# A change to a kernel

A Trainium2 kernel in raw Bass. Each change is traced through the code before it is run; then its result is given, and at the end why.

## The inputs

From the reference program:

~~~python
D_MODEL = 1024
BATCH = 1
SEQ = 128
DEPTH = 2
DEC_BATCH = 1
DEC_SEQ = 512
PAST_LEN = 128
GRID_W = 64
D_SSM = 1024
HEAD_DIM_SSM = 64
N_HEADS_SSM = D_SSM // HEAD_DIM_SSM
N_GROUPS_SSM = 4
D_STATE = 128
D_CONV = 5
SSD_CHUNK = 128
CONV_DIM = D_SSM + 2 * N_GROUPS_SSM * D_STATE
D_GMLP = 1024
N_GROUPS_GMLP = 8
GMLP_GROUP_DIM = D_GMLP // N_GROUPS_GMLP
GMLP_CHUNK = 128
IN_SIZES = (CONV_DIM, D_SSM, 2 * N_HEADS_SSM, D_GMLP, D_GMLP, D_GMLP, D_MODEL, D_MODEL)
D_IN = CONV_DIM + D_SSM + 2 * N_HEADS_SSM + 3 * D_GMLP + 2 * D_MODEL
EPS = 1e-6
kernel_name = 'hybrid_ssd_gmlp_diffusion_step'
_drawn_inputs = setup_inputs
def setup_inputs(seed: int = 0) -> dict:
    key = jax.random.key(seed)
    ks = jax.random.split(key, 24)
    nrm = jax.random.normal
    f32 = jnp.float32
    dt_lo = CONV_DIM + D_SSM
    dt_hi = dt_lo + 2 * N_HEADS_SSM
    w_in = nrm(ks[5], (DEPTH, D_MODEL, D_IN), f32) * D_MODEL ** -0.5
    w_in = w_in.at[:, :, dt_lo:dt_hi].multiply(0.1)
    dt_init = jnp.exp(jax.random.uniform(ks[8], (DEPTH, 2, N_HEADS_SSM), f32,
                                         np.log(1e-3), np.log(1e-1)))
    dt_bias = dt_init + jnp.log(-jnp.expm1(-dt_init))
    return {
        'x_prompt': nrm(ks[0], (BATCH, SEQ, D_MODEL), f32),
        'x_sample': nrm(ks[1], (DEC_BATCH, DEC_SEQ, D_MODEL), f32),
        'state_ssm': 0.5 * nrm(ks[2], (DEC_BATCH, DEPTH, 2, N_HEADS_SSM, HEAD_DIM_SSM, D_STATE), f32),
        'c': nrm(ks[3], (DEC_BATCH, D_MODEL), f32),
        'c_ctx': nrm(ks[4], (D_MODEL,), f32),
        'w_ada': nrm(ks[6], (DEPTH, D_MODEL, 3 * D_MODEL), f32) * 0.5 * D_MODEL ** -0.5,
        'b_ada': 0.01 * nrm(ks[7], (DEPTH, 3 * D_MODEL), f32),
        'norm_w': 1.0 + 0.1 * nrm(ks[9], (DEPTH, D_MODEL), f32),
        'w_in': w_in,
        'conv_w': nrm(ks[10], (DEPTH, D_CONV, CONV_DIM), f32) * D_CONV ** -0.5,
        'conv_b': 0.01 * nrm(ks[11], (DEPTH, CONV_DIM), f32),
        'dt_bias': dt_bias,
        'a_log': jnp.log(jax.random.uniform(ks[12], (DEPTH, 2, N_HEADS_SSM), f32, 1.0, 16.0)),
        'd_skip': 1.0 + 0.1 * nrm(ks[13], (DEPTH, N_HEADS_SSM), f32),
        'ssm_norm_w': 1.0 + 0.1 * nrm(ks[14], (DEPTH, D_SSM), f32),
        'w_out_m': nrm(ks[15], (DEPTH, D_SSM, D_MODEL), f32) * D_SSM ** -0.5,
        'sgu_ln_w': 1.0 + 0.1 * nrm(ks[16], (DEPTH, D_GMLP), f32),
        'sgu_ln_b': 0.1 * nrm(ks[17], (DEPTH, D_GMLP), f32),
        'w_sp': nrm(ks[18], (DEPTH, N_GROUPS_GMLP, GMLP_CHUNK, GMLP_CHUNK), f32) * GMLP_CHUNK ** -0.5,
        'b_sp': 1.0 + 0.1 * nrm(ks[19], (DEPTH, N_GROUPS_GMLP, GMLP_CHUNK), f32),
        'w_out_g': nrm(ks[20], (DEPTH, D_GMLP, D_MODEL), f32) * D_GMLP ** -0.5,
        'w_out': nrm(ks[21], (DEPTH, D_MODEL, D_MODEL), f32) * D_MODEL ** -0.5,
        'final_norm_w': 1.0 + 0.1 * nrm(ks[22], (D_MODEL,), f32),
    }
def setup_inputs(seed=0):
    import zlib
    import numpy as np
    out = dict(_drawn_inputs(seed))
    spreads = {}
    factors = {'conv_b': 2.886,
     'd_skip': 12.576,
     'sgu_ln_w': 5.518,
     'sgu_ln_b': 4.897,
     'b_sp': 5.325,
     'ssm_norm_w': 2.768}
    for name, (base, spread) in spreads.items():
        noise = np.random.default_rng([zlib.crc32(name.encode()), seed]).standard_normal(out[name].shape)
        drawn = base * np.exp(spread * noise) if base else spread * noise
        out[name] = __import__('jax').numpy.asarray(drawn.astype(out[name].dtype))
    for name, factor in factors.items():
        out[name] = (out[name] * factor).astype(out[name].dtype)
    return out
~~~

## The kernel

This version passes the check below. Parts that the changes do not touch are left out, as marked.

~~~python
from contextlib import ExitStack
import concourse.bass as bass
from concourse import mybir
P = 128
DEPTH, DM = 2, 1024
KC = DM // P
CTX, LAT = 128, 512
TOK = CTX + LAT
HALF = TOK // 2
GW, GH = 64, LAT // 64
NCH = TOK // P
NH, HD, NG = 16, 64, 4
HPG = NH // NG
GC = HPG * HD
TAPS = 5
PAD = TAPS // 2
CW = CTX + PAD + LAT
LAT0 = CTX + PAD
RAW = CW + 2 * PAD
PITCH = (RAW + 7) // 8 * 8
NCONV = 16
EPS = 1e-6
NT = NCONV + 8 + 16 + 8 + 32 + 8
N_TILES = 1 + NT
LAST = ((0, 3), (3, 5))
LAST_KS = (((0, 1), (1, 3), (3, 5), (5, 6), (6, 8)), ((0, 1), (1, 3), (3, 5), (5, 7), (7, 8)))
V_AT = (3, 4, 6, 7, 13, 15, 17, 19)
VT = 4
VKS = KC // VT
CONV_AT = tuple(p for p in range(24) if p not in V_AT)
T_UZ, T_G, T_ZM, T_M, T_OUT = 24, 40, 56, 64, 80
GLM_AT = (T_M, T_M + 1) + tuple(T_M + 2 * j for j in range(2, 8))
OM_AT = (T_M + 2, T_M + 3) + tuple(T_M + 2 * j + 1 for j in range(2, 8))
RAWT = NRAW = 3
DTG = 4
WQ = 4
KS = [k + KC // 2 * half for k in range(KC // 2) for half in (0, 1)]
def accumulator_uses():
# ... lines 39 to 42 left out
    for L in range(DEPTH):
        for p in range(NT):
            t = L * NT + p
            if p in V_AT:
                if V_AT.index(p) % VT == 0:
                    first = t
# ... lines 49 to 53 left out
            if not any(V_AT[i] < p < V_AT[i + VT - 1] for i in range(0, len(V_AT), VT)):
                at = 1 - at
            if p == 0 and L > 0:
                take(("dt", L))
# ... lines 58 to 63 stand in the diff
    if p in V_AT:
        return 17 + V_AT.index(p)
    if p >= T_OUT or p < T_G:
# ... lines 67 to 76 left out
AXX = mybir.AxisListType.X
A_UNITS = [(c, g) for g in range(NG) for c in range(NCH)]
B_UNITS = [(c, g) for c in range(NCH) for g in range(NG)]
NU = len(A_UNITS)
# ... lines 81 to 118 left out
def order_dve():
    out = [(8 * (T_UZ + n + 1) + 1, "uz", n) for n in range(1, 16, 2)]
    out += [(8 * (T_G + 2 * j + 2) + 1, "og", j) for j in range(8)]
    out += [(8 * p + k - 1.5, "a", n) for n, (p, k) in enumerate(A_AT) if 7 <= n < NU]
    out += [(at, "bn", c) for c, at in enumerate(BN_AT)] + [(8 * 26 + 7.5, "var", 0), (8 * 27 + 5, "rv", 0),
# ... lines 124 to 129 stand in the diff
    return [(what, n) for at, what, n in sorted(out)]
class Chain:
    def __init__(self, eng, sem):
        self.eng, self.sem, self.n = eng, sem, 0
    def mark(self, ins):
        ins.then_inc(self.sem, 1)
        self.n += 1
        return self.n
    def wait(self, n=None):
        self.eng.wait_ge(self.sem, self.n if n is None else n)
    def link(self, ins):
        self.mark(ins)
        self.wait()
def build(nc, xT, wts, wada, cT, bada, normw, finalw, ssmw, convw, dtb, alog, dskip, lnw, lnb,
# ... lines 144 to 146 left out
    xs_dram = nc.dram_tensor("xs_dram", (KC, NCH, P, P), F32, kind="Internal").ap()
    bs_dram = nc.dram_tensor("bs_dram", (NG, NCH, P, P), F32, kind="Internal").ap()
    xf_dram = nc.dram_tensor("xf_dram", (P, KC, TOK), F32, kind="Internal").ap()
    ex_dram = nc.dram_tensor("ex_dram", (DEPTH, NG, 2, HPG, TOK), F32, kind="Internal").ap()
# ... lines 151 to 156 left out
    def place(name, shape, at, dt=F32):
        return nc.alloc_sbuf_tensor_at(name, shape, dt, offset=at)
    def new(name, shape, dt=F32):
        n = 4
        for s in shape[1:]:
# ... lines 162 to 197 stand in the diff
    xo = place("xo", [P, 2, PITCH], r_t + 20 * PITCH)
    scp = place("scp", [P, KC, 32], r_t + 20 * PITCH)
    dts = place("dts", [P, KC, 2, 32], r_t + 28 * PITCH)
# ... lines 201 to 218 left out
    c_buf = [place(f"c_buf{i}", [P, TOK], r_c + i * TOK * 4) for i in range(5)]
# ... lines 220 to 248 left out
    mods = new("mods", [P, DEPTH * 3, 2, KC])
# ... lines 250 to 270 left out
    X = [ctx.enter_context(nc.psum_tensor(f"X{i}", [P, 512], F32)) for i in range(4)]
    def sem(name):
        return ctx.enter_context(nc.semaphore(name))
    w_landed, w_half = [sem("w_landed0"), sem("w_landed1")], [sem("w_half0"), sem("w_half1")]
    w_split, tile_done, w_go = sem("w_split"), sem("tile_done"), sem("w_go")
# ... lines 276 to 297 left out
    bt_ready, xw_ready, s_mm, s_out = sem("bt_ready"), sem("xw_ready"), sem("s_mm"), sem("s_out")
    bs_stored, bs_in = [sem(f"bs_stored{g}") for g in range(NG)], [sem(f"bs_in{g}") for g in range(NG)]
# ... lines 300 to 303 left out
    zt_ready = sem("zt_ready")
    wsphi_ready, wsplo_ready = sem("wsphi_ready"), sem("wsplo_ready")
    pbb_mm, pbb_ready, sp_mm, sp_used = sem("pbb_mm"), sem("pbb_ready"), sem("sp_mm"), sem("sp_used")
    ya_ready, yghi_ready, yg_ready = sem("ya_ready"), sem("yghi_ready"), sem("yg_ready")
    y2_ready, ymhi_ready, ym_ready = sem("y2_ready"), sem("ymhi_ready"), sem("ym_ready")
    ry_ready, gt_ready, mg_ready, mhi_ready, mh_ready = sem("ry_ready"), sem("gt_ready"), sem("mg_ready"), sem("mhi_ready"), sem("mh_ready")
    amul_ready, rs_ready = sem("amul_ready"), sem("rs_ready")
    phi_ready, plo_ready, sh_ready = sem("phi_ready"), sem("plo_ready"), sem("sh_ready")
    dtrow_ready, raw_ready = sem("dtrow_ready"), sem("raw_ready")
# ... lines 313 to 318 stand in the diff
    fin_ready, mga_in, fw_ready = sem("fin_ready"), sem("mga_in"), sem("fw_ready")
    mga_out = [sem("mga_out0"), sem("mga_out1")]
# ... lines 321 to 330 left out
    def acc_of(t):
        return acc[ACC_USES[t][0]]
    def f(ap):
        return ap.bitcast(F32)
    def chunk_off(c):
        return 0 if c == 0 else LAT0 + P * (c - 1)
    def xcols(pair, c):
# ... lines 338 to 345 stand in the diff
        return buf[:, 0:TOK].rearrange("p (b n) -> p b n", b=2)
    def store_y(eng, n):
        part, (k0, k1) = [(part, ks) for part in range(len(LAST)) for ks in LAST_KS[part]][n]
        rows = slice(P * LAST[part][0], P * LAST[part][1])
        eng.dma_start(yT[:, k0:k1, rows], xr[:, k0:k1, rows]).then_inc(out_done, 16)
    block = ctx.enter_context(nc.Block())
    @block.sync
    def _(sp):
        def weight(t, slot):
            L, p = divmod(t, NT)
            at = L * (N_TILES) + weight_at(p)
            dst, src = w_st[:, slot, :], wts[at, :, :]
            if p in V_AT:
                n, part = VKS * P, V_AT.index(p) % VT
                dst = dst.rearrange("p (t n) -> p t n", t=VT)
                src = wts[at - part:at - part + VT, :, n * part:n * (part + 1)].rearrange("t p n -> p t n")
# ... lines 362 to 373 left out
        def b_gather(L, g):
# ... lines 375 to 378 left out
            src = bs_dram[g, :, :, :].rearrange("c (b f) (q t) -> q f (c b) t", f=32, t=32)
# ... lines 380 to 382 left out
        def x_gather(L, j):
# ... lines 384 to 388 left out
            src = xs_dram[j, :, :, :].rearrange("c (b f) (q t) -> q f (c b) t", f=32, t=32)
# ... lines 390 to 394 left out
        def load_consts():
            for dst, src in ((convw_sb, convw), (dtb_sb, dtb), (finalw_sb, finalw), (ssmw_sb, ssmw),
                             (dskip_sb, dskip), (lnw_sb, lnw)):
                dst = dst[0:32] if dst is dtb_sb else dst[:]
# ... lines 399 to 472 left out
        own = Chain(pool, s_pool)
# ... lines 474 to 519 left out
    def _(pe):
        mm = nc.tensor.matmul
# ... lines 522 to 525 left out
        def v_tile(t, part, ready=None, hooks=()):
# ... lines 527 to 535 left out
            for i in range(VKS):
                k = VKS * part + i
                pe.wait_ge(w_split, WQ * t + 3 + i)
                if ready is not None:
                    for r in ready[0:2]:
                        pe.wait_ge(r, 8 * ready[2] + k + 1)
                for c, out in outs:
# ... lines 543 to 553 left out
                    step += 1
                    if step == VKS * NCH:
                        last.then_inc(tile_done, 1)
# ... lines 557 to 566 stand in the diff
                    if at == n + 1:
                        hook()
        def split_in(t, k):
            pe.wait_ge(w_split, WQ * t + k % WQ + 1 if t > 1 else FIRST_SPLIT[t][k // 2])
        def chunk(t, k, hi, lo, ready=None, more=0):
            a, s, cols = acc_of(t), t % 2, slice(k * P, (k + 1) * P)
            split_in(t, k)
            for n, (w, x) in enumerate(((w_hi, hi), (w_lo, hi), (w_hi, lo))):
                if ready is not None and n != 1:
                    pe.wait_ge(ready[n // 2], 8 * ready[2] + k + 1)
                for hf in range(2):
                    n1 = HALF + hf * more
                    last = mm(a[:, hf, 0:n1], w[:, s, cols], x[:, k, hf * HALF:hf * HALF + n1],
                              start=(k == 0 and n == 0), stop=(k == KC - 1 and n == 2))
            return last
# ... lines 582 to 603 left out
        def opening():
            ready = (phi_ready, plo_ready, 0)
# ... lines 606 to 644 left out
        def first_mm(n, ks=range(KC)):
# ... lines 646 to 823 left out
        keep_pace(2)
        first_tp(0)
# ... lines 826 to 832 stand in the diff
                                "sp": lambda: spatial(L, n), "b": lambda: b_burst(L, n)}[what]()
            def within(p):
                return [(k, stand(what, n)) for k, what, n in stands(p)]
# ... lines 836 to 838 left out
            else:
                pe.wait_ge(sh_ready, 2 * (L + 1))
                tile(T0, p_hi, p_lo, ready=(phi_ready, plo_ready, L), more=2,
                     hooks=[(4, lambda: stat_mm(2 * L)), (6, lambda: stat_bc(2 * L))])
# ... lines 843 to 845 left out
            for p in range(1 if L > 0 else 2, T_G):
                hooks = within(p)
# ... lines 848 to 854 stand in the diff
                else:
                    tile(T0 + p, *rows, ready=ready, hooks=hooks, more=more)
                if p == CUMS_AT:
                    dt_cums2(L)
# ... lines 859 to 865 stand in the diff
            for p in range(T_M, T_OUT):
# ... lines 867 to 873 stand in the diff
            for j in range(8):
                if L == DEPTH - 1 and j >= 6:
# ... lines 876 to 882 stand in the diff
                    job_mm(JOB_AT[L][T_OUT + j])
    @block.scalar
    def _(act):
        own = Chain(act, s_act)
        A = nc.scalar.activation
        def free(t, ins):
# ... lines 889 to 901 stand in the diff
        def rs_copy(n):
            act.wait_ge(rbc_ready, n + 1)
            A(c_buf[4][:, CTX:TOK], X[0][:, :], ACT.Copy)
            A(c_buf[4][:, 0:CTX], X[1][:, 0:P], ACT.Copy).then_inc(rs_ready, 1)
        def warm_root():
            own.link(A(warm[:, :], eps_sb[:, :], ACT.Sqrt))
        def square(n, k, src):
# ... lines 909 to 912 left out
            A(c_buf[2 + k % 2][:, :], src, ACT.Square).then_inc(sq_ready, 1)
        def final_weight(k, rows):
            A(xr[:, k, rows], xr[:, k, rows], ACT.Copy, scale=finalw_sb[:, k:k + 1]).then_inc(fw_ready, 1)
        act.wait_ge(c_in, 16)
        A(sc[:, 0, :, :], c_sb[:, :, :], ACT.Tanh, scale=0.5).then_inc(ct_ready, 1)
# ... lines 918 to 945 left out
        for L in range(DEPTH):
            T0 = L * NT
# ... lines 948 to 952 left out
            def dt_exp():
                act.wait_ge(dte_arg, L + 1)
                A(dtx[:, 0, :, :], dtx[:, 0, :, :], ACT.Exp, scale=-1.0).then_inc(dte_ready, 1)
# ... lines 956 to 964 stand in the diff
                for n, (dst, src) in enumerate(pieces(halves(raw_buf(p)), *raw_row(p), L)):
                    last = A(dst, src, ACT.Identity, bias=bsh[:, p, min(n, 1):min(n, 1) + 1])
                last.then_inc(raw_ready, 1)
            if L == 0:
# ... lines 969 to 975 left out
                A(p_hi[:, :, TOK:TOK + 2], mods[:, 0, :, :].rearrange("p v k -> p k v"), ACT.Copy).then_inc(sh_ready, 1)
# ... lines 977 to 1041 left out
            for p in range(T_UZ):
# ... lines 1043 to 1066 left out
                if i < NRAW:
                    if i > 0:
# ... lines 1069 to 1071 left out
                        for g in BS_AT.get(p, ()):
                            b_store(g)
# ... lines 1074 to 1082 stand in the diff
                    act.wait_ge(cum_ready, L + 1)
                    for d in range(2):
                        act.dma_start(cum_dram[L, NH * d:NH * (d + 1), :], cum_t[32 * d:32 * d + NH, :])\
# ... lines 1086 to 1088 left out
                    for rows in (slice(0, NH), slice(64, 64 + NH)):
                        A(c_buf[4][rows, :], cum_t[rows, :], ACT.Exp).then_inc(exr_ready, 1)
                    act.wait_ge(exr_ready, 2 * (L + 1))
                    for d in range(2):
                        act.dma_start(ex_dram[L, :, d, :, :], c_buf[4][64 * d:64 * d + NH, :]).then_inc(ex_stored, 16)
# ... lines 1094 to 1112 left out
            def load_ex(u):
                c, g = B_UNITS[u]
                rows = ex_dram[L, g, :, :, P * c:P * (c + 1)].rearrange("d (i e) t -> e (d i) t", e=2)
# ... lines 1116 to 1118 left out
            for what, n in order_act():
# ... lines 1120 to 1123 left out
                elif what == "wsphi":
                    act.wait_ge(wsp_in, 48 * (L + 1))
                    A(ones_r[:, :], ones[:, :], ACT.Copy)
                    A(wsp_hi[:, :, :], wsp_sb[:, :, :], ACT.Copy).then_inc(wsphi_ready, 1)
# ... lines 1128 to 1130 left out
                elif what == "yghi":
                    act.wait_ge(ya_ready, 8 * L + n + 1)
                    A(yg_hi[:, n, :], c_buf[4][:, :], ACT.Copy).then_inc(yghi_ready, 1)
                elif what == "uz":
                    t = T0 + T_UZ + n
                    act.wait_ge(tile_done, t + 1)
# ... lines 1137 to 1147 stand in the diff
                        act.wait_ge(cum_stored, 32 * (L + 1))
                        act.wait_ge(ex_stored, 32 * (L + 1))
                        act.wait_ge(scan_done, L + 1)
                        load_cum(0)
                        load_cum(1)
                elif what == "glg":
# ... lines 1154 to 1160 stand in the diff
                        d = dmat[:, (n - 1) % 2, :, :]
                        A(d, d, ACT.Exp).then_inc(e_ready, 1)
                        if n + 1 < NU:
                            load_cum(n + 1)
                    if n < NU:
                        c, g = B_UNITS[n]
                        act.wait_ge(cum_in[n % 2], 32 * (NU // 2 * L + n // 2 + 1))
                        if n >= 2:
                            act.wait_ge(m_ready, NU * L + n - 1)
# ... lines 1170 to 1176 left out
                        act.wait_ge(gm_ready, NU * L + n + 1)
# ... lines 1178 to 1183 left out
                    if HPG <= n - 1 < NU:
                        act.wait_ge(y_out, NU * L + n - 2)
                        load_ex(n - 1)
            for j in range(8):
# ... lines 1188 to 1194 stand in the diff
            act.dma_start(xr[:, :, :], xT if L == 0 else x_mid).then_inc(x_in, 16)
            def merge_hi(k):
                act.wait_ge(mg_ready, 8 * L + k + 1)
                A(mh_hi[:, k, :], mg[:, k, :], ACT.Copy).then_inc(mhi_ready, 1)
            for j in range(8):
                t = T0 + GLM_AT[j]
                act.wait_ge(tile_done, t + 1)
                if j == 0:
                    evacuated(act, t - 1)
                elif j == 1:
# ... lines 1205 to 1211 stand in the diff
                if j == 1:
                    act.wait_ge(rbc_ready, 2 * L + 2)
                    A(c_buf[2][:, CTX:TOK], X[0][:, :], ACT.Copy, scale=0.5)
                    A(c_buf[2][:, 0:CTX], X[1][:, 0:P], ACT.Copy, scale=0.5).then_inc(ry_ready, 1)
# ... lines 1216 to 1218 left out
            for j in range(8):
                if L == DEPTH - 1 and j == 7:
                    continue
                if L == DEPTH - 1 and j == 6:
                    act.wait_ge(sq_used, sq_base(2 * DEPTH) + KC - 2)
                    for part, (c0, c1) in enumerate(LAST):
                        rows = slice(P * c0, P * c1)
# ... lines 1226 to 1255 left out
    def _(dve):
        own = Chain(dve, s_dve)
        TT, STT, TS = nc.vector.tensor_tensor, nc.vector.scalar_tensor_tensor, nc.vector.tensor_scalar
        def free(t, ins):
            ins.then_inc(acc_free[ACC_USES[t][0]], 1)
# ... lines 1261 to 1325 left out
        own.link(STT(out=sc[:, 1, :, :], in0=sc[:, 0, :, :], scalar=1.0, in1=c_sb[:, :, :], op0=ALU.add, op1=ALU.mult))
# ... lines 1327 to 1352 left out
        for L in range(DEPTH):
            T0 = L * NT
# ... lines 1355 to 1366 left out
            def before(k):
                for v, cols, r in SEG:
# ... lines 1369 to 1374 stand in the diff
                    dve.wait_ge(dt_done, L + 1)
                else:
                    dve.wait_ge(tile_done, t + 1)
# ... lines 1378 to 1382 left out
                if p == 1:
                    dve.wait_ge(raw_ready, NRAW * L + 1)
# ... lines 1385 to 1469 left out
            def cum_rows():
                for at, sign in ((0, 1.0), (32, -1.0), (64, 1.0)):
                    rows = slice(at, at + NH)
# ... lines 1473 to 1500 left out
            for i in range(NCONV):
                ch = (i + 8) % NCONV
# ... lines 1503 to 1509 stand in the diff
                for tap in (0, 1, 3, 4):
                    ins = STT(out=o, in0=r[:, tap:tap + CW], scalar=w[:, tap:tap + 1], in1=o,
                              op0=ALU.mult, op1=ALU.add)
                    if tap < 4:
                        own.link(ins)
                    else:
# ... lines 1516 to 1521 stand in the diff
                else:
                    dst = xo[:, i % 2, 0:CW]
# ... lines 1524 to 1526 left out
                STT(out=dst, in0=cvt[:, 0:CW], scalar=1.0, in1=cv[:, i % 2, 0:CW],
                    op0=ALU.add, op1=ALU.mult).then_inc(conv_done, 1)
# ... lines 1529 to 1543 left out
            def scan(n):
# ... lines 1545 to 1556 left out
                ins = TT(to[:, :], to[:, :], scan_tmp[:, :], ALU.add)
# ... lines 1558 to 1598 left out
            def b_unit(b):
# ... lines 1600 to 1611 left out
                if b < NU:
                    s = b % 2
                    if b >= 2:
                        dve.wait_ge(m_ready, NU * L + b - 1)
                    TT(gm[:, s, 0, :], X[2][:, 0:P], tri[:, 0, :], ALU.mult)
                    TT(gm[:, s, 1, :], X[2][:, 0:P], maskb[:, :], ALU.mult).then_inc(gm_ready, 1)
# ... lines 1618 to 1623 left out
                if b < NU:
                    c, g = B_UNITS[b]
                    s = b % 2
                    dve.wait_ge(t_ready, NU * L + b + 1)
                    last = TT(dmat[:, s, :, :], cum_bc[s][:, 1, :, :], dmat[:, s, :, :], ALU.min)
                    last.then_inc(d_ready, 1)
# ... lines 1630 to 1635 stand in the diff
                    for hf in range(2):
                        ins = nc.vector.bn_stats(bst[:, n, 6 * hf:6 * hf + 6], v_tok[:, 4 * hf:4 * hf + 4, n, :])
                    own.mark(ins)
                elif what == "var":
                    own.wait()
# ... lines 1641 to 1650 left out
                elif what == "wsplo":
                    dve.wait_ge(wsphi_ready, L + 1)
                    TT(wsp_lo[:, :, :], wsp_sb[:, :, :], f(wsp_hi[:, :, :]), ALU.subtract).then_inc(wsplo_ready, 1)
# ... lines 1654 to 1661 left out
                elif what == "turn":
                    x_turn(n)
# ... lines 1664 to 1671 stand in the diff
                elif what == "sp":
                    sgu(n)
                elif what == "yglo":
                    dve.wait_ge(yghi_ready, 8 * L + n + 1)
                    TT(yg_lo[:, n, :], c_buf[4][:, :], f(yg_hi[:, n, :]), ALU.subtract).then_inc(yg_ready, 1)
                elif what == "og":
                    t = T0 + T_G + 2 * n + 1
                    evacuated(dve, t - 1)
                    dve.wait_ge(tile_done, t + 1)
                    if n == 1:
# ... lines 1682 to 1689 stand in the diff
                n = ada_step(L, p)
                if n is not None:
# ... lines 1692 to 1697 left out
            dve.wait_ge(y_out, NU * (L + 1))
            def add_skip(j):
                y = xf[:, j, :].rearrange("p (c n) -> p c n", n=P)
                dve.wait_ge(xf_in[2 * j // KC], 16 * (L + 1))
                return own.mark(STT(out=y, in0=y, scalar=dcol[:, j:j + 1], in1=x_tok[:, :, P * j:P * (j + 1)],
                                    op0=ALU.mult, op1=ALU.add))
            y_made = add_skip(0)
# ... lines 1705 to 1718 stand in the diff
                if L % 2 == 0:
                    z = c_buf[1][:, :]
                    STT(out=z, in0=y, scalar=0.5, in1=z, op0=ALU.mult, op1=ALU.mult).then_inc(y2_ready, 1)
# ... lines 1722 to 1730 left out
                dve.wait_ge(ymhi_ready, n + 1)
                STT(out=ym_lo[:, j, :], in0=c_buf[1][:, :], scalar=ssmw_sb[:, L, j:j + 1], in1=f(ym_hi[:, j, :]),
                    op0=ALU.mult, op1=ALU.subtract).then_inc(ym_ready, 1)
                later(T_ZM + j)
# ... lines 1735 to 1752 stand in the diff
                STT(out=mg[:, j, :], in0=mga[:, j, :], scalar=0.5, in1=mg[:, j, :],
                    op0=ALU.mult, op1=ALU.add).then_inc(mg_ready, 1)
# ... lines 1755 to 1762 left out
            for j in range(8):
                if L == DEPTH - 1 and j >= 6:
                    continue
# ... lines 1766 to 1774 stand in the diff
                if T_OUT + j - 1 in JOB_AT[L]:
                    job_out(NF - 1 + JOB_AT[L][T_OUT + j - 1])
                if L == 0 and T_OUT + j in SUMS_AT:
# ... lines 1778 to 1780 left out
                if L < DEPTH - 1:
# ... lines 1782 to 1786 left out
                    if j == 6:
                        dve.wait_ge(sh_ready, 2 * L + 3)
                        TT(p_lo[:, :, TOK:TOK + 2], mods[:, 3 * (L + 1), :, :].rearrange("p v k -> p k v"),
                           f(p_hi[:, :, TOK:TOK + 2]), ALU.subtract).then_inc(sh_ready, 1)
# ... lines 1791 to 1801 left out
        def last_scale(part, n):
            (c0, c1), (k0, k1) = LAST[part], LAST_KS[part][n]
            rows = slice(P * c0, P * c1)
# ... lines 1805 to 1808 left out
        def last_add(part, i):
            rows = slice(P * LAST[part][0], P * LAST[part][1])
# ... lines 1811 to 1843 left out
        L, _, n = w.shape
# ... lines 1845 to 1855 left out
    uz = np.stack([u_t, zg_t], axis=2).reshape(DEPTH, 16, P, KC * P)
# ... lines 1857 to 1865 left out
    ins = {
        "xT": xT, "wts": wts, "wada": wada,
        "cT": cols(np.stack([a["c_ctx"], a["c"][0]])).transpose(0, 2, 1),
        "bada": cols(a["b_ada"].reshape(DEPTH * 3, DM)), "normw": cols(a["norm_w"]),
        "finalw": cols(a["final_norm_w"]), "ssmw": cols(a["ssm_norm_w"]), "convw": conv,
        "dtb": a["dt_bias"].reshape(DEPTH, 32).T, "alog": a["a_log"].reshape(DEPTH, 32).T,
# ... lines 1872 to 1875 left out
    ins = {k: np.ascontiguousarray(v) for k, v in ins.items()}
# ... lines 1877 to 1887 left out
~~~

## The check

Each version is built for the chip and then run in the instruction-level simulator with its race detector on. The run must end, and the outputs must be finite and agree with the reference within bounds. A version can fail by a data race, a semaphore race, a deadlock, NaN or inf, wrong values, a read of memory that it has not written, or a refusal by the build. The simulator fills memory that was never written with NaN and refuses most reads of bytes that still belong to an earlier tile.

## Change 1, to the kernel above

~~~diff
--- before.py
+++ after.py
@@ -58,6 +58,13 @@
                 at = 1 - at
     return uses
 ACC_USES = accumulator_uses()
+WIDE = 3 * P
+NARROW = TOK - WIDE
+NW = (WIDE - CTX) // GW
+def joins():
+    return [t for t in range(DEPTH * NT) if t % NT >= RAWT and t % NT not in V_AT and t < DEPTH * NT - 2 and (t >= NT or t % NT < T_ZM)]
+JOINED = joins()
+JOIN_AT = {t: n for n, t in enumerate([t for t in JOINED if t % NT < T_OUT])}
 def weight_at(p):
     if p in CONV_AT:
         return 1 + CONV_AT.index(p)
@@ -124,6 +131,8 @@
                                                                              (8 * 28 + 1.5, "pbb", 0), (8 * 27 + 4, "wsplo", 0)]
     out += [(8 * 26 + 1, "turn", 6), (8 * 27 + 1, "turn", 7)]
     out += [(8 * 27 + 6 + 3 * c, "ln", c) for c in range(NCH)] + [(8 * (31 + i) + 1.5, "scan", i) for i in range(6)]
+    out += [(8 * (T_UZ + n + 1) - 0.1, "join", n) for n in range(16)]
+    out += [(8 * (T_G + 2 * j + 1) - 0.1, "join_glg", j) for j in range(8)]
     for j, (p, k) in enumerate(SP_AT):
         out += [(8 * p + k + 4, "sp", j), (8 * p + k + 7, "yglo", j)]
     out += [(8 * p + k, "b", n) for n, (p, k) in enumerate(B_AT)]
@@ -162,36 +171,40 @@
             n *= s
         return place(name, shape, region(n), dt)
     ACTB = KC * TOK * 4
+    def pair(name, first, second):
+        return place(name, [P, 2, (second - first) // 4], first, F32R)
+    def part_of(both, i):
+        return both[:, i, 0:KC * TOK].rearrange("p (k n) -> p k n", k=KC)
     r_h = region(ACTB)
-    h_hi = place("h_hi", [P, KC, TOK], r_h, F32R)
     r_hl = region(ACTB)
-    h_lo = place("h_lo", [P, KC, TOK], r_hl, F32R)
+    h_pair = pair("h_pair", r_h, r_hl)
+    h_hi, h_lo = part_of(h_pair, 0), part_of(h_pair, 1)
     h_pre = place("h_pre", [P, KC, TOK], r_hl)
     w_st = new("w_st", [P, 2, KC * P])
     w_hi = new("w_hi", [P, 2, KC * P], F32R)
     w_lo = new("w_lo", [P, 2, KC * P], F32R)
     r_v = region(ACTB)
     v_tok = place("v_tok", [P, KC, NCH, P], r_v)
-    yg_hi = place("yg_hi", [P, KC, TOK], r_v, F32R)
     mg = place("mg", [P, KC, TOK], r_v)
     xf = place("xf", [P, KC, TOK], r_v)
-    mh_lo = place("mh_lo", [P, KC, TOK], r_v, F32R)
     r_uz = region(KC * (TOK + 2) * 4)
     p_lo = place("p_lo", [P, KC, TOK + 2], r_uz, F32R)
     uz = place("uz", [P, KC, TOK], r_uz)
-    yg_lo = place("yg_lo", [P, KC, TOK], r_uz, F32R)
+    yg_pair = pair("yg_pair", r_v, r_uz)
+    yg_hi, yg_lo = part_of(yg_pair, 0), part_of(yg_pair, 1)
     mga = place("mga", [P, KC, TOK], r_uz)
     r_r = region(ACTB)
-    mh_hi = place("mh_hi", [P, KC, TOK], r_r, F32R)
+    mh_pair = pair("mh_pair", r_v, r_r)
+    mh_lo, mh_hi = part_of(mh_pair, 0), part_of(mh_pair, 1)
     r_x = region(ACTB)
     x_tok = place("x_tok", [P, NCH, DM], r_x)
     xr = place("xr", [P, KC, TOK], r_x)
     r_bc = region(8 * CW * 4)
     bc = place("bc", [P, 8, CW], r_bc)
-    ym_lo = place("ym_lo", [P, KC, TOK], r_bc, F32R)
     p_hi = place("p_hi", [P, KC, TOK + 2], r_bc, F32R)
     r_t = region(ACTB)
-    ym_hi = place("ym_hi", [P, KC, TOK], r_t, F32R)
+    ym_pair = pair("ym_pair", r_bc, r_t)
+    ym_lo, ym_hi = part_of(ym_pair, 0), part_of(ym_pair, 1)
     raw = place("raw", [P, 2, PITCH], r_t)
     cv = place("cv", [P, 2, PITCH], r_t + 8 * PITCH)
     cvt = place("cvt", [P, PITCH], r_t + 16 * PITCH)
@@ -313,6 +326,7 @@
     sel_ready, v_made, sums_made = sem("sel_ready"), sem("v_made"), sem("sums_made")
     dtw_in, dts_ready, dt_done = sem("dtw_in"), sem("dts_ready"), sem("dt_done")
     last_half, last_out = sem("last_half"), sem("last_out")
+    acc_joined = sem("acc_joined")
     exr_ready, ex_stored, ex_in = sem("exr_ready"), sem("ex_stored"), [sem("ex_in0"), sem("ex_in1")]
     xs_stored = [sem("xs_stored0"), sem("xs_stored1")]
     xf_stored, xf_in = [sem("xf_stored0"), sem("xf_stored1")], [sem("xf_in0"), sem("xf_in1")]
@@ -338,8 +352,17 @@
         return pair[1][:, 0:P] if c == 0 else pair[0][:, P * (c - 1):P * c]
     def sq_base(n):
         return (KC - 1) * n
+    def wide(t):
+        return acc_of(t)[:, 0, 0:WIDE]
+    def joined(eng, t):
+        eng.wait_ge(acc_joined, JOIN_AT[t] + 1)
     def evacuated(eng, t):
         eng.wait_ge(acc_free[ACC_USES[t][0]], ACC_USES[t][1] + 1)
+    def grid_rows(lat, L):
+        return lat.rearrange("p (r w) -> p r w", w=GW) if L % 2 == 0 else lat.rearrange("p (w r) -> p r w", r=GH)
+    def raw_row(i):
+        r = raw[:, i % 2, :]
+        return r[:, PAD:PAD + CTX], r[:, PAD + LAT0:PAD + LAT0 + LAT]
     def raw_buf(p):
         return c_buf[2 if p in ("dt", 2) else 3]
     def halves(buf):
@@ -557,10 +580,31 @@
                     for at, hook in hooks:
                         if step == -(-at * VKS * NCH // KC):
                             hook()
-        def tile(t, hi, lo, ready=None, hooks=(), more=0, ks=KS):
+        def wide_chunk(t, k, hi, lo, pair, ready=None):
+            s, cols = t % 2, slice(k * P, (k + 1) * P)
+            split_in(t, k)
+            a, b = wide(t), acc_of(t)[:, 1, :]
+            both = pair[:, :, k * TOK + WIDE:(k + 1) * TOK]
+            if ready is not None:
+                pe.wait_ge(ready[0], 8 * ready[2] + k + 1)
+            mm(a, w_hi[:, s, cols], hi[:, k, 0:WIDE], start=(k == 0), stop=False)
+            mm(a, w_lo[:, s, cols], hi[:, k, 0:WIDE], start=False, stop=False)
+            if k > 0:
+                mm(b[:, 0:NARROW], w_lo[:, s, cols], hi[:, k, WIDE:TOK], start=False, stop=False)
+            if ready is not None:
+                pe.wait_ge(ready[1], 8 * ready[2] + k + 1)
+            mm(a, w_hi[:, s, cols], lo[:, k, 0:WIDE], start=False, stop=(k == KC - 1))
+            last = mm(b.rearrange("p (s n) -> p s n", s=2), w_hi[:, s, cols], both, start=(k == 0), stop=(k == KC - 1))
+            if k == 0:
+                last = mm(b[:, 0:NARROW], w_lo[:, s, cols], hi[:, k, WIDE:TOK], start=False, stop=False)
+            return last
+        def tile(t, hi, lo, pair=None, ready=None, hooks=(), more=0, ks=KS):
             acc_ready(t)
             for n, k in enumerate(ks):
-                last = chunk(t, k, hi, lo, ready, more)
+                if t in JOINED:
+                    last = wide_chunk(t, k, hi, lo, pair, ready)
+                else:
+                    last = chunk(t, k, hi, lo, ready, more)
                 if n == KC - 1:
                     last.then_inc(tile_done, 1)
                 for at, hook in hooks:
@@ -826,7 +870,7 @@
         keep_pace(4)
         for L in range(DEPTH):
             T0 = L * NT
-            h = (h_hi, h_lo)
+            h = (h_hi, h_lo, h_pair)
             def stand(what, n):
                 return lambda: {"a": lambda: a_burst(L, n),
                                 "pbb": lambda: pbb_products(L),
@@ -848,7 +892,7 @@
                 if p == 2 - L:
                     hooks = [(6, lambda: dt_transposes(L))]
                 raw_rows = p < RAWT
-                rows, more = ((p_hi, p_lo), 2) if raw_rows else (h, 0)
+                rows, more = ((p_hi, p_lo, None), 2) if raw_rows else (h, 0)
                 ready = (hhi_ready, h_ready, L) if RAWT <= p < RAWT + 3 else None
                 if p in V_AT:
                     v_tile(T0 + p, V_AT.index(p) % VT, hooks=hooks, ready=ready)
@@ -859,7 +903,7 @@
             for j in range(8):
                 p = T_G + 2 * j
                 tile(T0 + p, *h, hooks=within(p))
-                tile(T0 + p + 1, yg_hi, yg_lo, ready=(yghi_ready, yg_ready, L) if j == 0 else None,
+                tile(T0 + p + 1, yg_hi, yg_lo, yg_pair, ready=(yghi_ready, yg_ready, L) if j == 0 else None,
                      hooks=within(p + 1))
             for j in range(8):
                 tile(T0 + T_ZM + j, *h, hooks=within(T_ZM + j))
@@ -867,7 +911,7 @@
                 if p in GLM_AT:
                     tile(T0 + p, *h, hooks=[(5, lambda: stat_mm(2 * L + 1))] if p == GLM_AT[1] else [])
                 else:
-                    tile(T0 + p, ym_hi, ym_lo, ready=(ymhi_ready, ym_ready, L) if p == OM_AT[0] else None,
+                    tile(T0 + p, ym_hi, ym_lo, ym_pair, ready=(ymhi_ready, ym_ready, L) if p == OM_AT[0] else None,
                          hooks=[(3, lambda: stat_bc(2 * L + 1))] if p == OM_AT[0] else [])
                 if p in JOB_AT[L]:
                     job_mm(JOB_AT[L][p])
@@ -876,7 +920,7 @@
                     if j == 6:
                         last_tiles(T0 + T_OUT + j, mh_hi, mh_lo)
                     continue
-                tile(T0 + T_OUT + j, mh_hi, mh_lo, ready=(mhi_ready, mh_ready, L) if j == 0 else None,
+                tile(T0 + T_OUT + j, mh_hi, mh_lo, mh_pair, ready=(mhi_ready, mh_ready, L) if j == 0 else None,
                      ks=range(KC) if j == 0 else KS,
                      hooks=[(4, lambda: job_mm(JOB_AT[L][T_OUT + 5]))] if j == 6 and L == 0 else [])
                 if T_OUT + j in JOB_AT[L] and j != 5:
@@ -889,13 +933,16 @@
             ins.then_inc(acc_free[ACC_USES[t][0]], 1)
         def pieces(a, dst_ctx, dst_lat, L):
             n0 = (HALF - CTX) // GW
-            if L % 2 == 0:
-                lat = dst_lat.rearrange("p (r w) -> p r w", w=GW)
-            else:
-                lat = dst_lat.rearrange("p (w r) -> p r w", r=GH)
+            lat = grid_rows(dst_lat, L)
             return [(dst_ctx, a[:, 0, 0:CTX]),
                     (lat[:, 0:n0, :], a[:, 0, CTX:HALF].rearrange("p (r w) -> p r w", w=GW)),
                     (lat[:, n0:GH, :], a[:, 1, 0:HALF].rearrange("p (r w) -> p r w", w=GW))]
+        def taken(t, dst, src, *how, **more):
+            if t not in JOINED:
+                return A(halves(dst), acc_of(t)[:, :, 0:HALF], *how, **more)
+            A(dst[:, 0:WIDE], wide(t), *how, **more)
+            joined(act, t)
+            return A(dst[:, WIDE:TOK], src[:, WIDE:TOK], *how, **more)
         def root(n):
             act.wait_ge(stat_ready, n + 1)
             A(rst[:, 0, :], X[0][:, 0:NCH], ACT.Sqrt, scale=1.0 / DM, bias=eps_sb[:, 0:1]).then_inc(root_ready, 1)
@@ -956,9 +1003,6 @@
             def dt_log():
                 act.wait_ge(dtu_ready, L + 1)
                 A(dtx[:, 2, :, :], dtx[:, 1, :, :], ACT.Ln).then_inc(dtl_ready, 1)
-            def raw_row(i):
-                r = raw[:, i % 2, :]
-                return r[:, PAD:PAD + CTX], r[:, PAD + LAT0:PAD + LAT0 + LAT]
             dt_row = c_buf[0][:, 0:CTX], c_buf[0][:, CTX:TOK]
             def raw_conv(p):
                 evacuated(act, T0 + p)
@@ -1074,9 +1118,11 @@
                         copies(p + 1)
                     continue
                 act.wait_ge(cv_ready, NCONV * L + i - 1)
-                for dst, src in pieces(acc_of(t), *raw_row(i), L):
-                    last = A(dst, src, ACT.Copy)
-                free(t, last)
+                ctx_row, lat_row = raw_row(i)
+                A(ctx_row, wide(t)[:, 0:CTX], ACT.Copy)
+                joined(act, t)
+                free(t, A(grid_rows(lat_row, L)[:, 0:NW, :],
+                          wide(t)[:, CTX:WIDE].rearrange("p (r w) -> p r w", w=GW), ACT.Copy))
                 if L == 0 and i == NRAW:
                     conv_tanh(NRAW - 1)
                 if i == 7:
@@ -1137,11 +1183,11 @@
                     if n % 2 == 0:
                         if 2 <= n <= 2 * NG:
                             act.wait_ge(s_mm, NU * L + NCH * n // 2)
-                        free(t, A(halves(uz[:, n // 2, :]), acc_of(t)[:, :, 0:HALF], ACT.Gelu_apprx_tanh))
+                        free(t, taken(t, uz[:, n // 2, :], uz[:, n // 2, :], ACT.Gelu_apprx_tanh))
                     else:
                         if n > 1:
                             evacuated(act, t - 2)
-                        A(halves(c_buf[0]), acc_of(t)[:, :, 0:HALF], ACT.Tanh, scale=0.5).then_inc(zt_ready, 1)
+                        taken(t, c_buf[0][:, :], c_buf[1][:, :], ACT.Tanh, scale=0.5).then_inc(zt_ready, 1)
                     if n == 11:
                         act.wait_ge(xt_done, 8 * (L + 1))
                     if n == 12:
@@ -1154,7 +1200,7 @@
                     t = T0 + T_G + 2 * n
                     act.wait_ge(tile_done, t + 1)
                     evacuated(act, t - 1)
-                    free(t, A(halves(c_buf[0]), acc_of(t)[:, :, 0:HALF], ACT.Tanh, scale=0.5))
+                    free(t, taken(t, c_buf[0][:, :], c_buf[0][:, :], ACT.Tanh, scale=0.5))
                 else:
                     if 1 <= n <= NU:
                         act.wait_ge(d_ready, NU * L + n)
@@ -1188,7 +1234,7 @@
                 t = T0 + T_ZM + j
                 act.wait_ge(tile_done, t + 1)
                 evacuated(act, t - 1)
-                A(halves(c_buf[0]), acc_of(t)[:, :, 0:HALF], ACT.Tanh, scale=0.5).then_inc(zt_ready, 1)
+                taken(t, c_buf[0][:, :], c_buf[1][:, :], ACT.Tanh, scale=0.5).then_inc(zt_ready, 1)
                 act.wait_ge(y2_ready, 8 * L + j + 1)
                 square(2 * L + 1, j, c_buf[1][:, :])
                 A(ym_hi[:, j, :], c_buf[1][:, :], ACT.Copy, scale=ssmw_sb[:, L, j:j + 1]).then_inc(ymhi_ready, 1)
@@ -1205,7 +1251,7 @@
                     act.wait_ge(ym_ready, 8 * (L + 1))
                 else:
                     evacuated(act, T0 + OM_AT[j - 2])
-                free(t, A(halves(c_buf[j % 2]), acc_of(t)[:, :, 0:HALF], ACT.Tanh, scale=0.5))
+                free(t, taken(t, c_buf[j % 2][:, :], c_buf[j % 2][:, :], ACT.Tanh, scale=0.5))
                 if j == 0:
                     root(2 * L + 1)
                     continue
@@ -1369,6 +1415,24 @@
                     last = STT(out=h_pre[:, k, cols], in0=xr[:, k, cols], scalar=amul[:, L, v, k:k + 1],
                                in1=r, op0=ALU.mult, op1=ALU.mult)
                 last.then_inc(hpre_ready, 1)
+            def join(p, dst):
+                t = T0 + p
+                if t in JOIN_AT:
+                    dve.wait_ge(tile_done, t + 1)
+                    both = acc_of(t)[:, 1, :].rearrange("p (s n) -> p n s", s=2)
+                    if len(dst.shape) == 3:
+                        both = both.rearrange("p (r w) s -> p r w s", w=GW)
+                    nc.vector.tensor_reduce(dst, both, AXX, ALU.add).then_inc(acc_joined, 1)
+            def gated(t, dst):
+                if t not in JOINED:
+                    return STT(out=halves(dst), in0=halves(c_buf[0]), scalar=1.0,
+                               in1=acc_of(t)[:, :, 0:HALF], op0=ALU.add, op1=ALU.mult)
+                joined(dve, t)
+                own.mark(STT(out=dst[:, WIDE:TOK], in0=c_buf[0][:, WIDE:TOK], scalar=1.0, in1=dst[:, WIDE:TOK],
+                             op0=ALU.add, op1=ALU.mult))
+                return STT(out=dst[:, 0:WIDE], in0=c_buf[0][:, 0:WIDE], scalar=1.0, in1=wide(t), op0=ALU.add, op1=ALU.mult)
+            def conv_join(i):
+                join(CONV_AT[i], grid_rows(raw_row(i)[1], L)[:, NW:GH, :])
             def unscaled(p):
                 t = ("dt", L) if p == "dt" else T0 + p
                 if p == "dt":
@@ -1503,7 +1567,10 @@
                 if i < NRAW:
                     dve.wait_ge(raw_ready, NRAW * L + i + 1)
                 else:
+                    if L > 0 or i > NRAW:
+                        conv_join(i)
                     evacuated(dve, T0 + CONV_AT[i])
+                    joined(dve, T0 + CONV_AT[i])
                 w = convw_sb[:, L, ch, :]
                 r, o = raw[:, i % 2, :], cv[:, i % 2, 0:CW]
                 own.link(TS(o, r[:, PAD:PAD + CW], w[:, PAD:PAD + 1], w[:, TAPS:TAPS + 1], ALU.mult, ALU.add))
@@ -1516,6 +1583,8 @@
                         ins.then_inc(cv_ready, 1)
                 if i == 1:
                     dt_plus()
+                if L == 0 and i == NRAW - 1:
+                    conv_join(NRAW)
                 dve.wait_ge(cvt_ready, NCONV * L + i + 1)
                 if i < 8:
                     dst = bc[:, i, :]
@@ -1630,6 +1699,16 @@
             for what, n in order_dve():
                 if what == "a":
                     a_unit(n)
+                elif what == "join" and n % 2 == 0:
+                    if 2 <= n <= 2 * NG:
+                        dve.wait_ge(s_mm, NU * L + NCH * n // 2)
+                    join(T_UZ + n, uz[:, n // 2, WIDE:TOK])
+                elif what == "join":
+                    own.wait()
+                    join(T_UZ + n, c_buf[1][:, WIDE:TOK])
+                elif what == "join_glg":
+                    evacuated(dve, T0 + T_G + 2 * n - 1)
+                    join(T_G + 2 * n, c_buf[0][:, WIDE:TOK])
                 elif what == "bn":
                     if n == 0:
                         dve.wait_ge(v_made, 2 * (L + 1))
@@ -1664,8 +1743,8 @@
                 elif what == "uz":
                     t, j = T0 + T_UZ + n, n // 2
                     dve.wait_ge(zt_ready, 16 * L + j + 1)
-                    free(t, STT(out=halves(c_buf[1]), in0=halves(c_buf[0]), scalar=1.0,
-                                in1=acc_of(t)[:, :, 0:HALF], op0=ALU.add, op1=ALU.mult))
+                    free(t, gated(t, c_buf[1][:, :]))
+                    own.wait()
                     evacuated(dve, t)
                     evacuated(dve, t - 1)
                     own.mark(TT(uz[:, j, :], uz[:, j, :], c_buf[1][:, :], ALU.mult))
@@ -1682,8 +1761,10 @@
                         dve.wait_ge(yg_ready, 8 * (L + 1))
                     if n >= 2:
                         dve.wait_ge(mga_out[n % 2], 16 * (KC // 2 * L + n // 2))
-                    free(t, STT(out=halves(c_buf[(1, 4)[n % 2]]), in0=halves(c_buf[0]), scalar=1.0,
-                                in1=acc_of(t)[:, :, 0:HALF], op0=ALU.add, op1=ALU.mult))
+                    dst = c_buf[(1, 4)[n % 2]][:, :]
+                    join(T_G + 2 * n + 1, dst[:, WIDE:TOK])
+                    free(t, gated(t, dst))
+                    own.wait()
                 else:
                     b_unit(n)
             def later(p):
@@ -1705,14 +1786,18 @@
             for j in range(8):
                 t = T0 + T_ZM + j
                 n = 8 * L + j
-                dve.wait_ge(zt_ready, 16 * L + 8 + j + 1)
+                if t not in JOINED:
+                    dve.wait_ge(zt_ready, 16 * L + 8 + j + 1)
                 if j > 0:
                     dve.wait_ge(ymhi_ready, n)
                     dve.wait_ge(ym_ready, n)
                 else:
                     dve.wait_ge(mga_out[0], 16 * KC // 2 * (L + 1))
-                free(t, STT(out=halves(c_buf[1]), in0=halves(c_buf[0]), scalar=1.0,
-                            in1=acc_of(t)[:, :, 0:HALF], op0=ALU.add, op1=ALU.mult))
+                if t in JOINED:
+                    join(T_ZM + j, c_buf[1][:, WIDE:TOK])
+                    dve.wait_ge(zt_ready, 16 * L + 8 + j + 1)
+                free(t, gated(t, c_buf[1][:, :]))
+                own.wait()
                 y = xf[:, j, :]
                 evacuated(dve, t)
                 own.wait(y_made)
@@ -1735,18 +1820,33 @@
             def merge_lo(k):
                 dve.wait_ge(mhi_ready, 8 * L + k + 1)
                 TT(mh_lo[:, k, :], mg[:, k, :], f(mh_hi[:, k, :]), ALU.subtract).then_inc(mh_ready, 1)
+            join(GLM_AT[0], c_buf[0][:, WIDE:TOK])
             rstd(2 * L + 1)
             for j in range(8):
                 p = T_M + 2 * j
                 t = T0 + OM_AT[j]
                 later(p)
+                if j > 1:
+                    own.wait()
+                    evacuated(dve, T0 + OM_AT[j - 2])
+                    join(GLM_AT[j], c_buf[j % 2][:, WIDE:TOK])
                 evacuated(dve, T0 + GLM_AT[j])
                 dve.wait_ge(ry_ready, L + 1)
                 g = c_buf[j % 2]
                 own.link(STT(out=g[:, :], in0=g[:, :], scalar=1.0, in1=c_buf[2][:, :], op0=ALU.add, op1=ALU.mult))
+                if j == 0:
+                    dve.wait_ge(ymhi_ready, 8 * (L + 1))
+                    join(GLM_AT[1], c_buf[1][:, WIDE:TOK])
                 dve.wait_ge(tile_done, t + 1)
-                ins = TT(halves(mg[:, j, :]), halves(g), acc_of(t)[:, :, 0:HALF], ALU.mult)
+                if t in JOINED:
+                    join(OM_AT[j], mg[:, j, WIDE:TOK])
+                    joined(dve, t)
+                    own.mark(TT(mg[:, j, WIDE:TOK], g[:, WIDE:TOK], mg[:, j, WIDE:TOK], ALU.mult))
+                    ins = TT(mg[:, j, 0:WIDE], g[:, 0:WIDE], wide(t), ALU.mult)
+                else:
+                    ins = TT(halves(mg[:, j, :]), halves(g), acc_of(t)[:, :, 0:HALF], ALU.mult)
                 free(t, ins)
+                own.wait()
                 evacuated(dve, t)
                 if j == 0:
                     dve.wait_ge(mga_in, 16 * (L + 1))
@@ -1766,9 +1866,16 @@
                 t = T0 + T_OUT + j
                 dve.wait_ge(tile_done, t + 1)
                 n0 = HALF
-                for v, cols, src in ((0, slice(0, CTX), acc_of(t)[:, 0, 0:CTX]),
-                                     (1, slice(CTX, n0), acc_of(t)[:, 0, CTX:HALF]),
-                                     (1, slice(n0, TOK), acc_of(t)[:, 1, 0:HALF])):
+                parts = [(0, slice(0, CTX), acc_of(t)[:, 0, 0:CTX]), (1, slice(CTX, n0), acc_of(t)[:, 0, CTX:HALF]),
+                         (1, slice(n0, TOK), acc_of(t)[:, 1, 0:HALF])]
+                if t in JOINED:
+                    own.mark(STT(out=xr[:, j, WIDE:TOK], in0=acc_of(t)[:, 1, NARROW:2 * NARROW],
+                                 scalar=mods[:, 3 * L + 2, 1, j:j + 1], in1=xr[:, j, WIDE:TOK], op0=ALU.mult, op1=ALU.add))
+                    parts = [(0, slice(0, CTX), wide(t)[:, 0:CTX]), (1, slice(CTX, WIDE), wide(t)[:, CTX:WIDE]),
+                             (1, slice(WIDE, TOK), acc_of(t)[:, 1, 0:NARROW])]
+                for v, cols, src in parts:
+                    if t in JOINED and cols.stop == TOK:
+                        own.wait()
                     last = STT(out=xr[:, j, cols], in0=src, scalar=mods[:, 3 * L + 2, v, j:j + 1],
                                in1=xr[:, j, cols], op0=ALU.mult, op1=ALU.add)
                 free(t, last)
~~~

### Trace

1. The hunks in order.
- Constants: WIDE=384, NARROW=256, NW=4; the lists `JOINED` and `JOIN_AT`.
- `order_dve`: 16 "join" and 8 "join_glg" items.
- SBUF: `h_pair`, `yg_pair`, `mh_pair`, `ym_pair` replace separate hi/lo tensors.
- Semaphore `acc_joined`; helpers `wide`, `joined`, `grid_rows`, `raw_row`.
- PE: `wide_chunk`, and `tile` with a `pair` argument.
- ACT: `taken`, the conv copy, and the uz, glg, zm and glm evacuations.
- DVE: `join`, `gated`, `conv_join`; the uz, og, ZM, merge and OUT consumers.

2. Which tiles join? NT=8+8+8+16+8+32+8=88. L=0 joins p=3..55 outside V_AT. L=1 joins t=91..173, p=3..85 outside V_AT. `JOIN_AT` drops p>=80. Per layer there are 13 conv tiles (CONV_AT[3]=5 to CONV_AT[15]=23), then 16 uz and 16 g tiles: 45 in L=0. L=1 adds 45, 8 ZM and 16 merge tiles. So p=64 of L=1 has index 45+45+8=98, and p=65 has index 99; `joined` for p=65 waits for 100.

3. Do the pair views reach the right bytes? ACTB=20480 bytes, so `h_pair` steps 5120 elements. `ym_pair` steps 8·642=5136 elements, and `part_of` cuts each half at 5120, so `ym_hi` still begins at `r_t`. `mh_pair` steps over `r_v` and `r_uz`, 20480+20544 bytes. Its declared second half runs on past `r_r`, but the reads use only the first 5120 elements there. `both` for k=7 ends at 5120. The bases are sound if `region` hands out consecutive offsets; its body is left out.

4. Is the accumulation legal? `a` takes 384 fp32 of one half and `b` 512 fp32 = 2048 bytes, one bank. The Trainium skill's PSUM page says a start clears bits over a whole bank, so order matters. At k=0 the first write to `b` is the `both` product with `start`, and `w_lo` adds to columns 0:256 after it. At k=4 (second in KS) `w_lo` adds first, with bits set. At k=7 `both` is last, with `stop`. For (lo, hi) pairs the slots swap, yet the reduction adds both. Values agree.

5. Can conv joins stall? L=0, i=3: ACT needs count 1 and only afterwards calls `conv_tanh(NRAW - 1)`. DVE would wait for that tanh at i=2, but `conv_join(NRAW)` stands before `dve.wait_ge(cvt_ready, ...)`. That case is closed. For i=4 onward the tanh placement is in omitted ACT lines. In conv, `joined(dve, ...)` orders the narrow part before the taps, while `evacuated` orders ACT's part. For the layout, rows 4:8 with 64 columns hold 256 elements, matching `both` after its rearrange.

6. Are uz and g joins in count order? uz join n has key 8(25+n)−0.1. glg j has 8(41+2j)−0.1, og j has 8(42+2j)+1. Thus uz 15 (319.9), glg 0 (327.9), og 0 (337), glg 1 (343.9): increasing t. For `c_buf[0]`, `evacuated(dve, T0 + T_G + 2 * n - 1)` puts the previous `gated` read first. For even uz tiles the `s_mm` wait is copied to DVE. For odd ones ACT reads `c_buf[1]` before `zt_ready`, and `gated` overwrites it only after that wait. og keeps its `mga_out` wait ahead of the join.

7. L=1 ZM, j=0: could DVE wait for `zt_ready` while ACT waits for the join? With `t in JOINED` the early `zt_ready` wait is skipped; `join(T_ZM + j, ...)` comes first and the wait follows. No cycle. For j=3, `ymhi_ready` 11 comes from ACT's j=2 pass, already issued. j=7 is alike.

8. Merge phase, L=1, first trip. DVE executes `join(GLM_AT[0], c_buf[0][:, WIDE:TOK])`, making 99. `rstd` can then proceed, since ACT's j=0 pass needs only 99 before `root(2 * L + 1)`.

9. Next, what does ACT do at j=1? t=88+65=153, which is in `JOINED`. Its order is: wait `tile_done`; `act.wait_ge(ym_ready, ...)`; `free(t, taken(t, c_buf[1][:, :], ...))`; then `if j == 1:` wait `rbc_ready` and `A(c_buf[2]...).then_inc(ry_ready, 1)`. Inside `taken`, the wide part is issued, then `joined(act, t)` blocks for `acc_joined` >= 100. The increment of `ry_ready` stands after this wait in the same instruction stream.

10. Who supplies increment 100? Only `join` increments `acc_joined` in the printed lines; the next is `join(GLM_AT[1], c_buf[1][:, WIDE:TOK])` in DVE's j=0 pass. Before it stand `evacuated(dve, T0 + GLM_AT[0])`, `dve.wait_ge(ry_ready, L + 1)` and the `own.link` on `g`. With L=1 the wait wants 2. L=0 gave 1 at its own j=1. The second printed increment is the one in step 9, which ACT has not reached. The omitted `later` stands ahead of the `ry_ready` wait but takes no join in the diff; an extra join there would break step 2's count.

11. Does L=0 escape, and could another order save L=1? In L=0 p=65 is not joined: `taken` returns the two-half copy at once and `join` does nothing. In L=1 both waits are on engine streams that do not pass a blocked instruction, and neither depends on DMA timing. ACT holds for DVE's join; DVE holds for ACT's `ry_ready`. The cycle closes on every schedule.

12. Remaining places. For j=2, `evacuated(dve, T0 + OM_AT[j - 2])` and `own.wait()` guard `c_buf[0]`, and the join precedes the wait for its GLM evacuation, so only j=0/1 is crossed. For T_OUT, j=0..5 of L=1 add the narrow slots in two STTs with `own.wait()` between them, one PSUM operand each. j=6 and 7 are not joined. `tensor_reduce` reads one PSUM input and writes fp32 to SBUF, which VectorE permits.

13. Weighing: values, bank use and join order hold in the printed code, with some orderings of `c_buf[1]` and `uz` resting on omitted lines. The certain fault is the cycle in layer 1: ACT's `joined` for GLM_AT[1] precedes `ry_ready`, while DVE's `ry_ready` wait precedes that join. The forecast is a deadlock.

Verdict before the run: it deadlocks (chance of passing: 4 in 100).

### Result

The version deadlocked.

~~~text
DeadlockException: Deadlock detected!
simulate(): machine quiescent with 10 timeline(s) still parked — deadlock:
  Core 0: ACT waits for DVE, DVE waits for ACT.
  The program has branches, so an instruction said to be still to come may never run.
  Core 0: ACT is stuck at I-13157 (Activation, kernel.py:945): acc_joined (Sem230) is 99 and must be >= 100. DVE I-16475 (TensorReduce, kernel.py:1425) would add 1, but comes 2 instructions after I-16471, where DVE is stuck; 14 more instructions would add to it.
  Core 0: DVE is stuck at I-16471 (TensorScalarPtr, kernel.py:1836): ry_ready (Sem210) is 1 and must be >= 2. ACT I-13160 (Activation, kernel.py:1261) would add 1, but comes 2 instructions after I-13157, where ACT is stuck.
  Core 0: SP is stuck at I-815 (DMACopy, kernel.py:393): ada_used (Sem124) is 25 and must be >= 26. DVE I-16492 (TensorScalarPtr, kernel.py:1322) would add 1, but comes 13 instructions after I-16471, where DVE is stuck; 6 more instructions would add to it.
  Core 0: PL is stuck at I-959 (EventSemaphore, just before kernel.py:516): tile_done (Sem105) is 155 and must be >= 156. PE I-10071 (Matmult, kernel.py:597) would add 
~~~

## Trying a fix

Step 10 found this fault: ACT needs `acc_joined` 100 and has 99, while DVE needs `ry_ready` 2 and has 1. The repair tried here places `join(GLM_AT[1], ...)` before that wait and replaces the order `ry_ready` gave after DVE's own `ym_lo` reads of `c_buf[1]`.

~~~diff
--- before.py
+++ after.py
@@ -1832,10 +1832,11 @@
                     join(GLM_AT[j], c_buf[j % 2][:, WIDE:TOK])
                 evacuated(dve, T0 + GLM_AT[j])
+                if j == 0:
+                    dve.wait_ge(ymhi_ready, 8 * (L + 1))
+                    dve.wait_ge(ym_ready, 8 * (L + 1))
+                    join(GLM_AT[1], c_buf[1][:, WIDE:TOK])
                 dve.wait_ge(ry_ready, L + 1)
                 g = c_buf[j % 2]
                 own.link(STT(out=g[:, :], in0=g[:, :], scalar=1.0, in1=c_buf[2][:, :], op0=ALU.add, op1=ALU.mult))
-                if j == 0:
-                    dve.wait_ge(ymhi_ready, 8 * (L + 1))
-                    join(GLM_AT[1], c_buf[1][:, WIDE:TOK])
                 dve.wait_ge(tile_done, t + 1)
                 if t in JOINED:
~~~

DVE now raises `acc_joined` to 100 before it needs `ry_ready`, so ACT can finish GLM_AT[1]. The join count order stays 99, 100, 101. Both waits count eight increments a layer, all issued before this phase, and guard the earlier reads of `c_buf[1]`. What remains is the untried rest of layer 1: the merge order of `mhi_ready` against later joins rests on omitted lines, as do the joined output tiles. A pass is likelier than not. Chance of passing: 82 in 100.

The patched version passed the check.

The pass confirms that the moved join breaks the cycle and that layer 1 then runs to its end; no chip run was made. It cures the fault and keeps the whole change. Pass j=0 now holds its update of `g` until the second GLM join is issued. Whether the `ym_ready` wait is needed is not shown by this pass.

## Why change 1 failed

An increment must not stand behind a wait that itself needs it. The rule comes from the code and the message. Before the change, ACT copied both halves of the tile at once, with no wait for DVE between them, so it always reached the `ry_ready` copy. The Trainium skill, in its PSUM page, calls the ScalarE and VectorE queues strict FIFO, so a chip would hang at the same place (not run).

The trace in hindsight. The forecast was right, and steps 8 to 11 decided it. The count of step 2 holds: 45+45+8=98 is the index of p=64, and all joins number 45+45+8+16=114. That leaves 15 after 99, which matches the message's one plus 14 more, and shows that no hidden join stood in `later`, the doubt of step 10. Step 3 rested on the unseen body of `region`, step 5 on omitted tanh placement, and step 13 on omitted orderings of `c_buf[1]` and `uz`. The patched version keeps all those lines and only moves one join of `c_buf[1]` behind an added wait, so its pass settles them for the check.

To carry over. When a change adds a handshake between two engines, list for each new wait the increments that stand behind it on its own stream, and check that the partner reaches its new increment without needing any of them; repeat this for each layer whose set of affected tiles differs.
